# A change to a kernel

A Trainium2 kernel in Tile for eight cores. Each change is traced through the code before it is run; then its result is given, and at the end why.

## The inputs

From the reference program:

~~~python
D_MODEL = 1024
BATCH = 1
SEQ = 512
DEPTH = 2
HEAD_DIM = 64
ROPE_THETA = 10000.0
GRID_W = 64
EPS = 1e-6
NEG_INF = -1e30
A_HEADS = 8
A_KV_HEADS = 2
A_BLOCK = 128
LRU_WIDTH = 512
LRU_BLOCKS = 8
LRU_BLOCK_W = LRU_WIDTH // LRU_BLOCKS
LRU_C = 8.0
CONV_W = 4
CONV_LEFT = 2
C_HEADS = 8
C_KV_HEADS = 2
C_HALF_WINDOW = 128
C_BLOCK = 128
D_PATTERNS = ((128, 1), (512, 4), (2048, 16))
D_GROUPS = 3
D_HEADS = 4
D_BLOCK = 64
N_BRANCH = 4
MLP_HIDDEN = 4 * D_MODEL
IN_SIZES = (
    A_HEADS * HEAD_DIM, A_KV_HEADS * HEAD_DIM, A_KV_HEADS * HEAD_DIM,
    LRU_WIDTH, LRU_WIDTH,
    C_HEADS * HEAD_DIM, C_KV_HEADS * HEAD_DIM, C_KV_HEADS * HEAD_DIM,
    D_GROUPS * D_HEADS * HEAD_DIM, D_GROUPS * D_HEADS * HEAD_DIM, D_GROUPS * D_HEADS * HEAD_DIM,
    N_BRANCH * D_MODEL,
)
N_IN = sum(IN_SIZES)
kernel_name = "hybrid_parallel_gated_encoder"
_drawn_inputs = setup_float32
def setup_float32(seed: int = 0) -> dict:
    key = jax.random.key(0)
    ks = jax.random.split(key, 20)
    f32 = jnp.float32
    def nrm(k, shape, scale):
        return jax.random.normal(k, shape, f32) * scale
    a0 = jax.random.uniform(ks[9], (DEPTH, 2, LRU_WIDTH), f32, 0.9, 0.999)
    p = a0 ** (1.0 / LRU_C)
    lru_lambda = jnp.log(p) - jnp.log1p(-p)
    return {
        "x": nrm(ks[0], (BATCH, SEQ, D_MODEL), 1.0),
        "norm_mix_g": 1.0 + nrm(ks[1], (DEPTH, D_MODEL), 0.02),
        "w_in": nrm(ks[2], (DEPTH, D_MODEL, N_IN), D_MODEL ** -0.5),
        "gate_bias": nrm(ks[3], (DEPTH, N_BRANCH, D_MODEL), 0.02),
        "qk_norm_g": 1.0 + nrm(ks[4], (DEPTH, 2, HEAD_DIM), 0.02),
        "conv_w": nrm(ks[5], (DEPTH, CONV_W, LRU_WIDTH), CONV_W ** -0.5),
        "conv_b": nrm(ks[6], (DEPTH, LRU_WIDTH), 0.02),
        "lru_gate_w": nrm(ks[7], (DEPTH, 2, 2, LRU_BLOCKS, LRU_BLOCK_W, LRU_BLOCK_W), LRU_BLOCK_W ** -0.5),
        "lru_gate_b": nrm(ks[8], (DEPTH, 2, 2, LRU_WIDTH), 0.02),
        "lru_lambda": lru_lambda,
        "sink_logit": nrm(ks[10], (DEPTH, C_HEADS), 1.0),
        "w_proj_a": nrm(ks[11], (DEPTH, A_HEADS * HEAD_DIM, D_MODEL), (A_HEADS * HEAD_DIM) ** -0.5),
        "w_proj_b": nrm(ks[12], (DEPTH, LRU_WIDTH, D_MODEL), LRU_WIDTH ** -0.5),
        "w_proj_c": nrm(ks[13], (DEPTH, C_HEADS * HEAD_DIM, D_MODEL), (C_HEADS * HEAD_DIM) ** -0.5),
        "w_proj_d": nrm(ks[14], (DEPTH, D_HEADS * HEAD_DIM, D_MODEL), (D_HEADS * HEAD_DIM) ** -0.5),
        "w_out": nrm(ks[15], (DEPTH, D_MODEL, D_MODEL), D_MODEL ** -0.5),
        "norm_mlp_g": 1.0 + nrm(ks[16], (DEPTH, D_MODEL), 0.02),
        "w_mlp1": nrm(ks[17], (DEPTH, D_MODEL, MLP_HIDDEN), D_MODEL ** -0.5),
        "w_mlp2": nrm(ks[18], (DEPTH, MLP_HIDDEN, D_MODEL), MLP_HIDDEN ** -0.5),
        "norm_final_g": 1.0 + nrm(ks[19], (D_MODEL,), 0.02),
    }
def setup_float32(seed=0):
    import zlib
    import numpy as np
    out = dict(_drawn_inputs(seed))
    spreads = {}
    factors = {'gate_bias': 8.0,
     'qk_norm_g': 8.0,
     'lru_gate_b': 8.0,
     'sink_logit': 8.0,
     'norm_final_g': 2.871}
    for name, (base, spread) in spreads.items():
        noise = np.random.default_rng([zlib.crc32(name.encode()), seed]).standard_normal(out[name].shape)
        drawn = base * np.exp(spread * noise) if base else spread * noise
        out[name] = __import__('jax').numpy.asarray(drawn.astype(out[name].dtype))
    for name, factor in factors.items():
        out[name] = (out[name] * factor).astype(out[name].dtype)
    return out
def setup_inputs():
    return {k: jnp.asarray(v).astype(jnp.bfloat16) for k, v in setup_float32(0).items()}
~~~

## The kernel

This version passes the check below. Parts that the changes do not touch are left out, as marked.

~~~python
import numpy as np
import ml_dtypes
import concourse.bass as bass
from concourse import mybir
BF = mybir.dt.bfloat16
F32 = mybir.dt.float32
ALU = mybir.AluOpType
AF = mybir.ActivationFunctionType
AX = mybir.AxisListType
GROUPS = [list(range(8))]
CORES = ("core_a", "core_b", "hbm")
NEG = -1e30
EPS = 1e-6
I0 = (0, 16, 48, 64)
VEC = dict(gbias=0, qkg=8, convw=10, convb=18, lgb=20, lam=24)
NVEC = 26
def input_shard_spec():
    return {
        "x": (None, CORES, None),
        "gate_bias": (None, None, CORES),
        "conv_w": (None, None, CORES),
        "conv_b": (None, CORES),
# ... lines 23 to 33 left out
def _rope(pos, dim):
    inv = 10000.0 ** (-np.arange(0, dim, 2, dtype=np.float64) / dim)
    ang = pos.astype(np.float64)[:, None] * inv[None, :]
    return np.cos(ang).T, np.sin(ang).T
# ... lines 38 to 40 left out
    cc, cs = _rope(t % 64, 32)
    sc, ss = _rope(t, 64)
# ... lines 43 to 46 left out
    def qk(c, s):
        return np.stack([np.concatenate([c * 0.125, c], 0), np.concatenate([s * 0.125, s], 0)], 1)
# ... lines 49 to 58 left out
        pc, ps = s_c[:, tt], s_s[:, tt]
# ... lines 60 to 62 left out
    def rot(kind):
        m = np.zeros((64, 64))
        if kind == "a":
            pairs = [(o + u, o + 16 + u) for o in (0, 32) for u in range(16)]
        else:
            pairs = [(u, 32 + u) for u in range(32)]
        for x1, x2 in pairs:
            m[x2, x1] = -1.0
            m[x1, x2] = 1.0
        return m
# ... lines 73 to 79 left out
    def neg(valid):
        return np.where(valid, 0.0, NEG)
# ... lines 82 to 94 left out
def kernel(tc, ins, outs):
# ... lines 96 to 98 left out
    V, S, G, T = nc.vector, nc.scalar, nc.gpsimd, nc.tensor
# ... lines 100 to 103 left out
    cpool = tc.tile_pool(name="const", bufs=1)
    wpool = tc.tile_pool(name="weights", bufs=1)
    apool = tc.tile_pool(name="acts", bufs=1)
    pmm = tc.tile_pool(name="pmm", bufs=4, space=bass.MemoryType.PSUM)
    pbig = tc.tile_pool(name="pbig", bufs=2, space=bass.MemoryType.PSUM)
    E = mybir.EngineType
    order = tc.manual_schedule(engines={E.SP, E.Activation, E.PE, E.DVE})
    ppar = T.partition_id() % 2
    with cpool as cp, wpool as wp, apool as ap, pmm as pm, pbig as pb, order:
        def ct(shape, dt, name):
            return cp.tile(list(shape), dt, name=name)
        def mm(shape=(128, 512), dt=F32, name="mm"):
            return pm.tile(list(shape), dt, name=name, tag="mm")
        def big():
            return pb.tile([128, 2, 512], F32, name="sbig", tag="sbig")
        def at(shape, dt, name, tag=None, bufs=None):
            return ap.tile(list(shape), dt, name=name, tag=tag or name, **({"bufs": bufs} if bufs else {}))
        def dep(later, first):
            tc.add_manual_dep(later.ins, first.ins.name, mybir.DependencyInfo(
                mybir.DependencyClass.Sync, mybir.DependencyReason.DATA), reason="pace loads")
# ... lines 124 to 128 left out
        S.dma_start(out=mats[:], in_=tabs["mats"][:, :, :])
# ... lines 130 to 132 left out
        ident, _, blk, _, _, r_s = (mats[:, j, :] for j in range(6))
        W = []
        w_in = ins["w_in"]
        for l in range(2):
            W.append({
                "in": wp.tile([128, 8, 1600], BF, name=f"win{l}"),
                "ab": wp.tile([128, 8, 128], BF, name=f"wab{l}"),
                "cd": wp.tile([128, 8, 128], BF, name=f"wcd{l}"),
            })
        hd, kv, dh, gd = pid * 64, (pid // 4) * 64, (pid // 2) * 64, pid * 128
        GATE = [(1088 + 128 * b, 128, 4864 + 1024 * b, gd) for b in range(4)]
        WIN = [
# ... lines 145 to 154 left out
        def queue_in(l, a=0, b=None):
            wv = w_in[l].rearrange("(k p) c -> p k c", p=128)
            for dst, n, base, step in WIN[a:b]:
                pend.append((W[l]["in"][:, :, dst:dst + n], wv[:, :, bass.ds(step + base, n)]))
        def queue_proj(l):
            for key, lo, nm in (("ab", 0, "w_proj_a"), ("ab", 64, "w_proj_b"), ("cd", 0, "w_proj_c")):
                pend.append((W[l][key][lo:lo + 64, :, :], ins[nm][l].rearrange("(r p) c -> p r c", p=64)))
            pend.append((W[l]["cd"][64:128, 0:4, :], ins["w_proj_d"][l].rearrange("(r p) c -> p r c", p=64)))
        def queue_rest(l):
            wo = wp.tile([128, 8, 1024], BF, name="wo", tag="wo")
            w1 = wp.tile([128, 8, 512], BF, name="w1", tag="w1")
            w2 = wp.tile([128, 4, 1024], BF, name="w2", tag="w2")
            for t, nm, step in ((wo, "w_out", 2), (w1, "w_mlp1", 4), (w2, "w_mlp2", 2)):
                src = ins[nm][l].rearrange("(k p) c -> p k c", p=128)
                for k in range(0, t.shape[1], step):
                    pend.append((t[:, k:k + step, :], src[:, k:k + step, :]))
            W[l].update(wo=wo, w1=w1, w2=w2)
        def load(n, after=None):
            for j in range(min(n, len(pend))):
                dst, src = pend.pop(0)
                d = nc.sync.dma_start(out=dst, in_=src)
                if after is not None and j == 0:
                    dep(d, after)
# ... lines 178 to 191 left out
        def vload(key, off, n, src, lo=0, hi=128):
            r0 = VEC[key] + off
            pend.append((vraw[r0:r0 + n, lo:hi], src))
        def vecs(key, n):
            return vec[:, VEC[key]:VEC[key] + n]
# ... lines 197 to 208 left out
        gw = ct([128, 2, 2, 128], BF, "gw")
        G.memset(gw[:], 0.0)
        tab_a = ct([128, 2, 512], F32, "tab_a")
        tab_c = ct([128, 2, 512], BF, "tab_c")
        tk0 = ct([128, 2, 4, 64], BF, "tk0")
        par = pid % 2
        td = ct([128, 4, 256], BF, "td")
# ... lines 216 to 239 left out
        def col(val, name):
            t = ct([128, 1], F32, name)
            V.memset(t[:], val)
            return t
        tiny = col(1e-30, "tiny")
        lnhalf = col(float(np.log(0.5)), "lnhalf")
        qz = [ct([128, 256], BF, f"qz{g}") for g in range(2)]
# ... lines 247 to 251 left out
        sink = ct([128, 2], F32, "sink")
        lgbh = ct([128, 4], F32, "lgbh")
        gbh = ct([128, 8], F32, "gbh")
        sp4 = ct([128, 2], F32, "sp4")
        sp4n = ct([128, 2], F32, "sp4n")
        sp8n = ct([128, 2], F32, "sp8n")
        dg = ct([128, 2, 2, 128], BF, "dg")
        convw, convb, qkg = vecs("convw", 8), vecs("convb", 2), vecs("qkg", 2)
# ... lines 260 to 284 left out
        def exchange(dst_all, parts):
            with tc.collective(replica_groups=GROUPS, shared_outs=dst_all, sems=len(parts)) as cc:
                incs = []
                for j, (dst, src, kw) in enumerate(parts):
                    incs.append(cc.remote_dma_broadcast_einops(dst, src, remote_sem=cc.sems[j], **kw))
                for j, (dst, src, kw) in enumerate(parts):
                    cc.wait_inc(cc.sems[j], incs[j], acquire=[dst])
        def warm(n):
            ps = mm(name="warm")
            for _ in range(n):
                T.matmul(ps[:], ident, mats[:, 0:4, :], start=True, stop=True)
        REP = dict(repeat="R p f -> S p R f")
        REPK = dict(repeat="R p k t -> S p k R t")
        HALF = (slice(0, 256), slice(256, 512))
        KO = [(c, i, 4 * (i // 2) + 2 * c + i % 2) for c in range(2) for i in range(4)]
        def sumsq(x, parts):
            ssq = at([128, 2], F32, "ssq")
            for c, sl in enumerate(parts):
                junk = at([128, 512], BF, "junk", tag="sq")
                S.activation(junk[:, sl], x[:, sl], AF.Square, accum_out=ssq[:, c:c + 1])
            ps = mm((128, 1), F32, "ps_ssq")
            for c in range(len(parts)):
                T.matmul(ps[:], pair[:], ssq[:, c:c + 1], start=(c == 0), stop=(c == len(parts) - 1))
            return ps
        def rstd_of(x, parts=HALF):
            ps = sumsq(x, parts)
            ms = at([128, 1], F32, "ms")
            V.tensor_scalar(ms[:], ps[:], EPS, None, op0=ALU.add)
            r = at([128, 1], F32, "rstd")
            G.tensor_tensor(r[:], ms[:], mhalf[:], op=ALU.pow)
            return r
        mhalf = col(-0.5, "mhalf")
        def hq(t, c):
            return t[:, 2 * c:2 * c + 2, :].rearrange("p q (h t) -> p h q t", h=2)
        def chunk_t(x, c, j, l, dt, idm):
            pt = mm((128, 2, 128), dt, "pt")
            for q in range(2):
                T.transpose(pt[:, q, :], x[:, 256 * c + 128 * q:256 * c + 128 * q + 128], idm)
            src = pt[:].rearrange("p q (h t) -> p h q t", h=2)
            g = gains[:, j, l, :, 2 * c:2 * c + 2].unsqueeze(3).broadcast_to([128, 2, 2, 64])
            return src, g
        def v4(t):
            return t.rearrange("p (h q) t -> p h q t", h=2)
# ... lines 328 to 384 left out
        ACT_ONLY = {mybir.EngineType.Activation}
        L, R = slice(0, 64), slice(64, 128)
        def layer(l, x):
# ... lines 388 to 396 left out
            warm(3)
            def pace(n, ins_):
                load(n, ins_)
            def proj(c0, n, name, src=None):
                ps = mm((n, 512), F32, name)
                for c, i, k in KO:
                    T.matmul(ps[:], win[:, k, c0:c0 + n], hn[c][:, i, :], start=(c == 0 and i == 0), stop=(c == 1 and i == 3))
                return ps
            def proj_par(c0, n, name):
                ps = mm((n, 256), F32, name)
                for c, i, k in KO:
                    mv = hn[c][:, i, :].rearrange("p (i b q) -> p q b i", b=2, q=2)[:, bass.ds(ppar, 1)].rearrange("p q b i -> p (q b) i")
                    T.matmul(ps[:], win[:, k, c0:c0 + n], mv, start=(c == 0 and i == 0), stop=(c == 1 and i == 3))
                return ps
            def accum(ps, c0, src, cs, first, last, n=128):
                for c in cs:
                    for i in range(4):
                        k = 4 * (i // 2) + 2 * c + i % 2
                        T.matmul(ps[:], win[:, k, c0:c0 + n], src[c][:, i, :], start=(first and c == 0 and i == 0), stop=(last and c == 1 and i == 3))
            psa = mm(name="qka")
            accum(psa, 0, hn, (0, 1), True, False)
            for c in range(2):
                V.tensor_tensor(hn[c], hn[c], rbc.unsqueeze(1).broadcast_to([128, 4, 512]), op=ALU.mult)
            bxy, qkc = mm(name="bxy"), mm(name="qkc")
            accum(bxy, 256, hn, (0,), True, False)
            accum(qkc, 128, hn, (0,), True, False)
            accum(bxy, 256, hn, (1,), False, True)
            accum(qkc, 128, hn, (1,), False, True)
            V.tensor_copy(xpad[L, 2:514], bxy[L, :])
            S.activation(xpad[R, 0:512], bxy[L, :], AF.Copy)
            yv = at([128, 512], BF, "yv")
            V.tensor_copy(yv[R, :], bxy[R, :])
            y2 = at([128, 512], BF, "y2")
            gy = y2
            G.tensor_tensor(y2[R], yv[R], yv[R], op=ALU.mult)
            G.tensor_scalar(y2[R], y2[R], 0.044715, 1.0, op0=ALU.mult, op1=ALU.add)
            G.tensor_tensor(y2[R], y2[R], yv[R], op=ALU.mult)
            def rope(ps, cs, sn, outs_):
                n, f = ps.shape[0], ps.shape[1]
                t = at([n, f], BF, "re", bufs=3)
                S.activation(t[:], ps[:], AF.Copy)
                a1 = at([n, f], BF, "rope1", bufs=2)
                G.tensor_tensor(a1[:], t[:], cs, op=ALU.mult)
                def turn():
                    pr = mm((n, f), F32, "rot")
                    T.matmul(pr[:], r_s[0:n, 0:n], t[:], start=True, stop=True)
                    def fin():
                        a2_ = at([n, f], BF, "rope2")
                        V.tensor_tensor(a2_[:], pr[:], sn, op=ALU.mult)
                        res = []
                        for nm, sl in outs_:
                            if isinstance(nm, str):
                                o = at([sl.stop - sl.start, f], BF, nm)[:]
                            else:
                                o = nm[sl, :]
                            V.tensor_tensor(o, a1[sl, :], a2_[sl, :], op=ALU.add)
                            res.append(o)
                        return res
                    return fin
                return turn
            accum(psa, 0, hl, (0,), False, False)
            psc = mm(name="conv")
            for t in range(2):
                T.matmul(psc[:], dg[:, l, t, :], xpad[:, t:t + 512], start=(t == 0), stop=(t == 1))
            turn = rope(qkc, tab_c[:, 0, :], tab_c[:, 1, :], [("qc", L), ("kc", R)])
            xc = at([128, 512], BF, "xc")
            S.activation(xc[L, :], psc[L, :], AF.Identity, bias=convb[L, l:l + 1])
            V.tensor_scalar(xc[R, ::-1], psc[R, :], convb[R, l:l + 1], None, op0=ALU.add)
            accum(psa, 0, hl, (1,), False, True)
            psg = []
            for g in range(2):
                ps = mm(name="lg")
                T.matmul(ps[:], gw[:, l, g], xc[:], start=True, stop=True)
                psg.append(ps)
            def tanh_g(g):
                tg = at([128, 512], F32, f"tg{g}")
                S.activation(tg[:], psg[g][:], AF.Tanh, scale=0.5, bias=lgbh[:, 2 * l + g:2 * l + g + 1])
                return tg
            sq = at([128, 512], BF, "sq")
            S.activation(sq[:], psa[:], AF.Square)
            th0 = tanh_g(0)
            fin = turn()
            qc, kc = fin()
            ty = at([128, 512], F32, "lru_t")
            S.activation(ty[:], th0[:], AF.Tanh, scale=sp4[:, l:l + 1], bias=sp4[:, l:l + 1])
            a2 = at([128, 512], F32, "lru_a2")
            S.activation(a2[:], th0[:], AF.Exp, scale=sp8n[:, l:l + 1], bias=sp8n[:, l:l + 1])
            V.scalar_tensor_tensor(a2[:], a2[:], 1.0, ty[:], op0=ALU.add, op1=ALU.mult)
            qs = at([128, 512], F32, "qs")
            S.activation(qs[:], psa[:], AF.Copy, scale=qkg[:, l:l + 1])
            th1 = tanh_g(1)
            t1 = at([128, 512], F32, "t1")
            G.tensor_tensor(t1[:], qs[:], tab_a[:, 0, :], op=ALU.mult)
            vs = at([128, 4, 4, 64], BF, "vs")
            kt = vs[:, :, 3, :]
            vps = []
            def values(n2):
                ps = mm((128, 2, 256), F32, "vps")
                for u_ in range(2):
                    n = 2 * n2 + u_
                    for c, i, k in KO:
                        T.matmul(ps[:, u_, :], hn[c][:, i, 128 * n:128 * n + 128], win[:, k, 384:640], start=(c == 0 and i == 0), stop=(c == 1 and i == 3))
                vps.append(ps)
            def values_out(n2):
                return S.activation(vs[:, 2 * n2:2 * n2 + 2].rearrange("p n b e -> p n (b e)"), vps[n2][:], AF.Copy)
            q12p = proj_par(704, 128, "q12ps")
            k12p = proj_par(832, 128, "k12ps")
            pss = mm(name="pss")
            T.matmul(pss[:], ident, rb[:, 1, :], start=True, stop=False)
            T.matmul(pss[:], blk, sq[:], start=False, stop=True)
            prt = mm(name="rota")
            T.matmul(prt[:], ra[:], qs[:], start=True, stop=True)
            S.activation(a2[:], a2[:], AF.Ln, bias=tiny[:])
            rs = at([128, 512], F32, "rs")
            S.activation(rs[:], pss[:], AF.Ln, scale=1.0 / 64)
            pace(1, S.activation(rs[:], rs[:], AF.Exp, scale=-0.5))
            q0p = proj_par(640, 64, "q0ps")
            B_ = slice(0, 128)
            turn0 = rope(q0p, td[L, 0, :], td[L, 1, :], [("q0", L)])
            turn1 = rope(q12p, td[:, 0, :], td[:, 1, :], [(qz[0], L), (qz[1], R)])
            turn2 = rope(k12p, td[:, 2, :], td[:, 3, :], [("k12", B_)])
            V.tensor_tensor(qs[:], prt[:], tab_a[:, 1, :], op=ALU.mult)
            V.tensor_tensor(t1[:], t1[:], qs[:], op=ALU.add)
            gt = at([128, 4, 512], BF, "gt")
            gps = {}
            def gate(b):
                gps[b] = proj(1088 + 128 * b, 128, "gps")
            def gate_out(b):
                return S.activation(gt[:, b, :], gps[b][:], AF.Tanh, scale=0.5, bias=gbh[:, 4 * l + b:4 * l + b + 1])
            if l == 0:
                V.tensor_copy(sink[:], sinkr[:])
            def recip_diag(ls, n, name):
                ri = at([128, n], F32, name + "r")
                V.reciprocal(ri[:], ls[:])
                d = at([128, n, 128], BF, name)
                for j in range(n):
                    V.tensor_scalar(d[:, j, :], ident, ri[:, j:j + 1], None, op0=ALU.mult)
                return d
            def kbs_of(n):
                return [kb for kb in (n - 1, n, n + 1) if 0 <= kb < 4]
            mcx = at([128, 4], F32, "mcx")
            nmc = at([128, 4], F32, "nmc")
            pc = at([128, 4, 384], BF, "pc")
            lc = at([128, 4], F32, "lc")
            sc = []
            for n2 in range(2):
                sp = big()
                sc.append(sp)
                for u_ in range(2):
                    n = 2 * n2 + u_
                    kbs = kbs_of(n)
                    w_ = 128 * len(kbs)
                    T.matmul(sp[:, u_, 0:w_], qc[:, 128 * n:128 * n + 128], kc[:, 128 * kbs[0]:128 * kbs[0] + w_], start=True, stop=False)
                    edge = [kb for kb in kbs if kb != n]
                    for kb in edge:
                        mo = 128 * (kb - n) + 256
                        o = 128 * (kb - kbs[0])
                        T.matmul(sp[:, u_, o:o + 128], ident, mskc[:, mo:mo + 128], start=False, stop=(kb == edge[-1]))
            for n in range(4):
                w_ = 128 * len(kbs_of(n))
                V.tensor_reduce(mcx[:, n:n + 1], sc[n // 2][:, n % 2, 0:w_], axis=AX.X, op=ALU.max)
            V.tensor_scalar(nmc[:], mcx[:], sink[:, l:l + 1], -1.0, op0=ALU.max, op1=ALU.mult)
            V.tensor_tensor(t1[:], t1[:], rs[:], op=ALU.mult)
            values(0)
            fins = [t() for t in (turn0, turn1, turn2)]
            values(1)
            es = at([128, 4], F32, "es")
            S.activation(es[:], nmc[:], AF.Exp, bias=sink[:, l:l + 1])
            qa = at([128, 512], BF, "qa")
            ka = at([128, 512], BF, "ka")
            kl = at([64, 512], BF, "kl")
            S.activation(ka[R], t1[R], AF.Copy)
            S.activation(qa[L], t1[L], AF.Copy)
            G.tensor_copy(ka[L], ka[R])
            V.tensor_tensor(kl[:], t1[R], ka[R], op=ALU.subtract)
            V.tensor_tensor(qa[R], t1[L], qa[L], op=ALU.subtract)
            def exp_c(n):
                w_ = 128 * len(kbs_of(n))
                return S.activation(pc[:, n, 0:w_], sc[n // 2][:, n % 2, 0:w_], AF.Exp, bias=nmc[:, n:n + 1], accum_out=lc[:, n:n + 1])
            exp_c(0)
            pace(2, exp_c(1))
            exp_c(2)
            pace(1, exp_c(3))
            values_out(0)
            pace(2, values_out(1))
            (q0,), _, (k12,) = (f() for f in fins)
            V.tensor_tensor(lc[:], lc[:], es[:], op=ALU.add)
            dc = recip_diag(lc, 4, "dc")
            ka1 = at([128, 4, 64], BF, "ka1")
            G.tensor_tensor(ka1[:], kt, tk0[:, 0], op=ALU.mult)
            ka2 = at([128, 4, 64], BF, "ka2", tag="rope2")
            V.tensor_tensor(ka2[:].rearrange("p n (h e) -> p n h e", h=2), kt.rearrange("p n (h e) -> p n h e", h=2)[:, :, ::-1, :],
                            tk0[:, 1].rearrange("p n (h e) -> p n h e", h=2), op=ALU.mult)
            V.tensor_tensor(ka1[:], ka1[:], ka2[:], op=ALU.add)
            a = at([128, 512], F32, "lru_a")
            S.activation(a[:], th0[:], AF.Exp, scale=sp4n[:, l:l + 1], bias=sp4n[:, l:l + 1])
            sr = at([128, 512], BF, "sr", tag="lru_t")
            S.activation(sr[:], a2[:], AF.Exp, scale=0.5, bias=lnhalf[:])
            xs = at([128, 512], BF, "xs")
            G.tensor_tensor(xs[:], xc[:], sr[:], op=ALU.mult)
            S.activation(y2[R], y2[R], AF.Tanh, scale=0.7978845608028654)
            ma = at([128, 4], F32, "ma")
            nma = at([128, 4], F32, "nma")
            pa = at([128, 4, 512], BF, "pa")
            la = at([128, 4], F32, "la")
            sa = []
            for n2 in range(2):
                sp = big()
                sa.append(sp)
                h2_ = slice(2 * n2, 2 * n2 + 2)
                for u_ in range(2):
                    ns = slice(256 * n2 + 128 * u_, 256 * n2 + 128 * u_ + 128)
                    T.matmul(sp[:, u_, :], qa[:, ns], ka[:], start=True, stop=False)
                    T.matmul(sp[:, u_, :], qa[L, ns], kl[:], start=False, stop=True)
                V.tensor_reduce(ma[:, h2_], sp[:], axis=AX.X, op=ALU.max)
                V.tensor_scalar(nma[:, h2_], ma[:, h2_], -1.0, None, op0=ALU.mult)
            def exp_a(n):
                return S.activation(pa[:, n, :], sa[n // 2][:, n % 2, :], AF.Exp, bias=nma[:, n:n + 1], accum_out=la[:, n:n + 1])
            exp_a(0)
            pace(2, exp_a(1))
            vtp = proj_par(960, 128, "vtps")
            vt = at([128, 256], BF, "vt")
            pct = at([128, 4, 3, 128], BF, "pct")
            def turn_c(n):
                m = len(kbs_of(n))
                pt = mm((128, 3, 128), F32, "ptp")
                for j in range(m):
                    T.matmul(pt[:, j, :], pc[:, n, 128 * j:128 * j + 128], dc[:, n, :], start=True, stop=True)
                if n % 2:
                    V.tensor_copy(pct[:, n, 0:m], pt[:, 0:m])
                else:
                    S.activation(pct[:, n, 0:m], pt[:, 0:m], AF.Copy)
            def val_c(n):
                kbs = kbs_of(n)
                for j, kb in enumerate(kbs):
                    T.matmul(poc[:, 128 * n:128 * n + 128], vs[:, kb, 1, :], pct[:, n, j, :], start=(j == 0), stop=(j == len(kbs) - 1))
            pkt = mm((64, 4, 128), BF, "pkt")
            for n in range(4):
                T.transpose(pkt[:, n, :], ka1[:, n, :], ident)
            k0 = at([64, 512], BF, "k0")
            V.tensor_copy(k0[:], pkt[:].rearrange("p n t -> p (n t)"))
            turn_c(0)
            turn_c(1)
            exp_a(2)
            pace(2, exp_a(3))
            V.tensor_copy(vt[:], vtp[:])
            turn_c(2)
            turn_c(3)
            da = recip_diag(la, 4, "da")
            poc = mm((64, 512), F32, "poc")
            for n in range(4):
                val_c(n)
            md = at([128, 2], F32, "md")
            md2 = at([128, 2], F32, "md2")
            nmd = at([128, 2], F32, "nmd")
            s0 = big()
            s1 = mm((128, 2, 256), F32, "s1")
            T.matmul(s1[:], ident, msk12[:].rearrange("p (g b) i -> p g (b i)", g=2), start=True, stop=False)
            for g in range(2):
                for b in range(2):
                    bs = slice(128 * b, 128 * b + 128)
                    T.matmul(s1[:, g, bs], qz[g][:, bs], k12[:, bs], start=False, stop=(g == 1 and b == 1))
                T.matmul(s0[:, g, :], ident, msk0[:, g, :], start=True, stop=False)
            for b in range(2):
                T.matmul(s0[:, b, :], q0[:, 128 * b:128 * b + 128], k0[:], start=False, stop=True)
            V.tensor_reduce(md2[:], s1[:].rearrange("p g (b i) -> p b g i", b=2), axis=AX.XY, op=ALU.max)
            V.tensor_reduce(md[:], s0[:], axis=AX.X, op=ALU.max)
            V.tensor_tensor(md[:], md[:], md2[:], op=ALU.max)
            V.tensor_scalar(nmd[:], md[:], -1.0, None, op0=ALU.mult)
            ld = at([128, 2], F32, "ld")
            ld2 = at([128, 2], F32, "ld2")
            p0 = at([128, 2, 512], BF, "p0", tag="tg0")
            p12 = at([128, 2, 2, 128], BF, "p12")
            def exp_d(b):
                S.activation(p12[:, b], s1[:, :, 128 * b:128 * b + 128], AF.Exp, bias=nmd[:, b:b + 1], accum_out=ld2[:, b:b + 1])
                return S.activation(p0[:, b, :], s0[:, b, :], AF.Exp, bias=nmd[:, b:b + 1], accum_out=ld[:, b:b + 1])
            pat = at([128, 4, 4, 128], BF, "pat")
            def turn_a(n, e):
                pt = mm((128, 4, 128), F32, "ptp")
                for kb in range(4):
                    T.matmul(pt[:, kb, :], pa[:, n, 128 * kb:128 * kb + 128], da[:, n, :], start=True, stop=True)
                if e:
                    V.tensor_copy(pat[:, n], pt[:])
                else:
                    S.activation(pat[:, n], pt[:], AF.Copy)
            turn_a(0, 0)
            yc = at([64, 512], BF, "yc")
            S.activation(yc[:], poc[:], AF.Copy)
            turn_a(1, 0)
            gate(0)
            exp_d(0)
            exp_d(1)
            u = th1
            V.scalar_tensor_tensor(u[:], th1[:], 1.0, xs[:], op0=ALU.add, op1=ALU.mult)
            turn_a(2, 1)
            turn_a(3, 1)
            h = at([128, 512], BF, "lru_h", tag="xc")
            V.tensor_tensor(ld[:], ld[:], ld2[:], op=ALU.add)
            dd = recip_diag(ld, 2, "dd")
            V.tensor_tensor_scan(h[:], a[:], u[:], 0.0, op0=ALU.mult, op1=ALU.add)
            gate(1)
            pace(2, gate_out(0))
            v12 = at([128, 2, 128], BF, "v12")
            ps = mm((128, 2, 128), BF, "v12ps")
            for b in range(2):
                T.transpose(ps[:, b, :], vt[:, 128 * b:128 * b + 128], ident)
            pt0 = mm((128, 4, 2, 64), F32, "ptp")
            pt1 = mm((128, 2, 2, 128), F32, "ptp")
            for b in range(2):
                for kb in range(4):
                    T.matmul(pt0[:, kb, b, :], p0[:, b, 128 * kb:128 * kb + 128], dd[:, b, I0[kb]:I0[kb] + 64], start=True, stop=True)
                for g in range(2):
                    T.matmul(pt1[:, b, g, :], p12[:, b, g, :], dd[:, b, :], start=True, stop=True)
            pace(2, gate_out(1))
            pd0 = at([128, 4, 2, 64], BF, "pd0")
            S.activation(pd0[:], pt0[:], AF.Copy)
            V.tensor_copy(v12[:], ps[:])
            pd1 = at([128, 2, 2, 128], BF, "pd1")
            V.tensor_copy(pd1[:], pt1[:])
            poa = mm((64, 512), F32, "poa")
            for kb in range(4):
                T.matmul(poa[:], vs[:, kb, 0, :], pat[:, :, kb, :], start=(kb == 0), stop=(kb == 3))
            psh = mm(name="hsum")
            T.matmul(psh[R, :], mats[:, 0, 0:64], h[:], start=True, stop=False)
            T.matmul(psh[R, :], mats[:, 0, 64:128], h[:, ::-1], start=False, stop=True)
            V.scalar_tensor_tensor(gy[R], y2[R], 1.0, yv[R], op0=ALU.add, op1=ALU.mult)
            yb = at([128, 512], BF, "yb", tag="sq")
            V.scalar_tensor_tensor(yb[R, :], psh[R, :], 0.5, gy[R, :], op0=ALU.mult, op1=ALU.mult)
            ya = at([64, 512], BF, "ya")
            S.activation(ya[:], poa[:], AF.Copy)
            pod = mm((128, 2, 128), F32, "pod")
            for b in range(2):
                for g in range(2):
                    T.matmul(pod[R, b, :], v12[:, b, 64 * g:64 * g + 64], pd1[:, b, g, :], start=(g == 0), stop=False)
                for kb in range(4):
                    T.matmul(pod[R, b, I0[kb]:I0[kb] + 64], vs[:, kb, 2, :], pd0[:, kb, b, :], start=False, stop=(kb == 3))
            yd = at([128, 256], BF, "yd", tag="vt")
            V.tensor_copy(yd[R, :], pod[R].rearrange("p b i -> p (b i)"))
            gate(2)
            pace(2, gate_out(2))
            yab = at([128, 8, 512], BF, "yab", tag="b1")
            ycd = at([128, 8, 512], BF, "ycd", tag="b2")
            exchange([yab[:], ycd[:]], [
                (ycd[L], yc[:], REP),
                (yab[R], yb[R, :], REP),
                (yab[L], ya[:], REP),
                (ycd[R, :, 0:256], yd[R, :], REP),
            ])
            gate(3)
            gate_out(3)
            mt = at([128, 4, 512], BF, "mt", tag="pa")
            def merge(pairs, pre=None):
                ps = {b: mm(name="pj") for b in pairs}
                for r in range(8):
                    for b in pairs:
                        wt, yt = (wab, yab) if b < 2 else (wcd, ycd)
                        s = (L, R, L, R)[b]
                        if b < 3:
# ... lines 755 to 836 left out
        fin = at([128, 2, 256], BF, "fin", tag="mg")
# ... lines 838 to 849 left out
~~~

## The check

Each version is built for the chip and then run in the instruction-level simulator with its race detector on. The run must end, and the outputs must be finite and agree with the reference within bounds. A version can fail by a data race, a semaphore race, a deadlock, NaN or inf, wrong values, a read of memory that it has not written, or a refusal by the build. The simulator fills memory that was never written with NaN and refuses most reads of bytes that still belong to an earlier tile. Tile gives a tile its slot at its first write; tiles of one tag take their slots in the order in which the code first writes them, while other ready work may be reordered; a deadlock over slots is found when the kernel is built.

## Change 1, to the kernel above

~~~diff
--- before.py
+++ after.py
@@ -428,13 +428,14 @@
             V.tensor_copy(yv[R, :], bxy[R, :])
             y2 = at([128, 512], BF, "y2")
             gy = y2
-            G.tensor_tensor(y2[R], yv[R], yv[R], op=ALU.mult)
-            G.tensor_scalar(y2[R], y2[R], 0.044715, 1.0, op0=ALU.mult, op1=ALU.add)
-            G.tensor_tensor(y2[R], y2[R], yv[R], op=ALU.mult)
-            def rope(ps, cs, sn, outs_):
+            accum(psa, 0, hl, (0, 1), False, True)
+            def rope(ps, cs, sn, outs_, on_act=False):
                 n, f = ps.shape[0], ps.shape[1]
                 t = at([n, f], BF, "re", bufs=3)
-                S.activation(t[:], ps[:], AF.Copy)
+                if on_act:
+                    S.activation(t[:], ps[:], AF.Copy)
+                else:
+                    V.tensor_copy(t[:], ps[:])
                 a1 = at([n, f], BF, "rope1", bufs=2)
                 G.tensor_tensor(a1[:], t[:], cs, op=ALU.mult)
                 def turn():
@@ -454,75 +455,33 @@
                         return res
                     return fin
                 return turn
-            accum(psa, 0, hl, (0,), False, False)
             psc = mm(name="conv")
             for t in range(2):
                 T.matmul(psc[:], dg[:, l, t, :], xpad[:, t:t + 512], start=(t == 0), stop=(t == 1))
-            turn = rope(qkc, tab_c[:, 0, :], tab_c[:, 1, :], [("qc", L), ("kc", R)])
-            xc = at([128, 512], BF, "xc")
-            S.activation(xc[L, :], psc[L, :], AF.Identity, bias=convb[L, l:l + 1])
-            V.tensor_scalar(xc[R, ::-1], psc[R, :], convb[R, l:l + 1], None, op0=ALU.add)
-            accum(psa, 0, hl, (1,), False, True)
-            psg = []
-            for g in range(2):
-                ps = mm(name="lg")
-                T.matmul(ps[:], gw[:, l, g], xc[:], start=True, stop=True)
-                psg.append(ps)
-            def tanh_g(g):
-                tg = at([128, 512], F32, f"tg{g}")
-                S.activation(tg[:], psg[g][:], AF.Tanh, scale=0.5, bias=lgbh[:, 2 * l + g:2 * l + g + 1])
-                return tg
+            turn = rope(qkc, tab_c[:, 0, :], tab_c[:, 1, :], [("qc", L), ("kc", R)], True)
+            fin = turn()
             sq = at([128, 512], BF, "sq")
             S.activation(sq[:], psa[:], AF.Square)
-            th0 = tanh_g(0)
-            fin = turn()
-            qc, kc = fin()
-            ty = at([128, 512], F32, "lru_t")
-            S.activation(ty[:], th0[:], AF.Tanh, scale=sp4[:, l:l + 1], bias=sp4[:, l:l + 1])
-            a2 = at([128, 512], F32, "lru_a2")
-            S.activation(a2[:], th0[:], AF.Exp, scale=sp8n[:, l:l + 1], bias=sp8n[:, l:l + 1])
-            V.scalar_tensor_tensor(a2[:], a2[:], 1.0, ty[:], op0=ALU.add, op1=ALU.mult)
             qs = at([128, 512], F32, "qs")
             S.activation(qs[:], psa[:], AF.Copy, scale=qkg[:, l:l + 1])
-            th1 = tanh_g(1)
             t1 = at([128, 512], F32, "t1")
             G.tensor_tensor(t1[:], qs[:], tab_a[:, 0, :], op=ALU.mult)
-            vs = at([128, 4, 4, 64], BF, "vs")
-            kt = vs[:, :, 3, :]
-            vps = []
-            def values(n2):
-                ps = mm((128, 2, 256), F32, "vps")
-                for u_ in range(2):
-                    n = 2 * n2 + u_
-                    for c, i, k in KO:
-                        T.matmul(ps[:, u_, :], hn[c][:, i, 128 * n:128 * n + 128], win[:, k, 384:640], start=(c == 0 and i == 0), stop=(c == 1 and i == 3))
-                vps.append(ps)
-            def values_out(n2):
-                return S.activation(vs[:, 2 * n2:2 * n2 + 2].rearrange("p n b e -> p n (b e)"), vps[n2][:], AF.Copy)
-            q12p = proj_par(704, 128, "q12ps")
-            k12p = proj_par(832, 128, "k12ps")
+            xc = at([128, 512], BF, "xc")
+            V.tensor_scalar(xc[L, :], psc[L, :], convb[L, l:l + 1], None, op0=ALU.add)
+            V.tensor_scalar(xc[R, ::-1], psc[R, :], convb[R, l:l + 1], None, op0=ALU.add)
+            qc, kc = fin()
             pss = mm(name="pss")
             T.matmul(pss[:], ident, rb[:, 1, :], start=True, stop=False)
             T.matmul(pss[:], blk, sq[:], start=False, stop=True)
             prt = mm(name="rota")
             T.matmul(prt[:], ra[:], qs[:], start=True, stop=True)
-            S.activation(a2[:], a2[:], AF.Ln, bias=tiny[:])
             rs = at([128, 512], F32, "rs")
             S.activation(rs[:], pss[:], AF.Ln, scale=1.0 / 64)
             pace(1, S.activation(rs[:], rs[:], AF.Exp, scale=-0.5))
-            q0p = proj_par(640, 64, "q0ps")
-            B_ = slice(0, 128)
-            turn0 = rope(q0p, td[L, 0, :], td[L, 1, :], [("q0", L)])
-            turn1 = rope(q12p, td[:, 0, :], td[:, 1, :], [(qz[0], L), (qz[1], R)])
-            turn2 = rope(k12p, td[:, 2, :], td[:, 3, :], [("k12", B_)])
             V.tensor_tensor(qs[:], prt[:], tab_a[:, 1, :], op=ALU.mult)
             V.tensor_tensor(t1[:], t1[:], qs[:], op=ALU.add)
-            gt = at([128, 4, 512], BF, "gt")
-            gps = {}
-            def gate(b):
-                gps[b] = proj(1088 + 128 * b, 128, "gps")
-            def gate_out(b):
-                return S.activation(gt[:, b, :], gps[b][:], AF.Tanh, scale=0.5, bias=gbh[:, 4 * l + b:4 * l + b + 1])
+            q12p = proj_par(704, 128, "q12ps")
+            B_ = slice(0, 128)
             if l == 0:
                 V.tensor_copy(sink[:], sinkr[:])
             def recip_diag(ls, n, name):
@@ -552,53 +511,71 @@
                         mo = 128 * (kb - n) + 256
                         o = 128 * (kb - kbs[0])
                         T.matmul(sp[:, u_, o:o + 128], ident, mskc[:, mo:mo + 128], start=False, stop=(kb == edge[-1]))
-            for n in range(4):
+            def max_c(n):
                 w_ = 128 * len(kbs_of(n))
                 V.tensor_reduce(mcx[:, n:n + 1], sc[n // 2][:, n % 2, 0:w_], axis=AX.X, op=ALU.max)
-            V.tensor_scalar(nmc[:], mcx[:], sink[:, l:l + 1], -1.0, op0=ALU.max, op1=ALU.mult)
+            def exp_c(n):
+                w_ = 128 * len(kbs_of(n))
+                return S.activation(pc[:, n, 0:w_], sc[n // 2][:, n % 2, 0:w_], AF.Exp, bias=nmc[:, n:n + 1], accum_out=lc[:, n:n + 1])
             V.tensor_tensor(t1[:], t1[:], rs[:], op=ALU.mult)
-            values(0)
-            fins = [t() for t in (turn0, turn1, turn2)]
-            values(1)
-            es = at([128, 4], F32, "es")
-            S.activation(es[:], nmc[:], AF.Exp, bias=sink[:, l:l + 1])
             qa = at([128, 512], BF, "qa")
             ka = at([128, 512], BF, "ka")
             kl = at([64, 512], BF, "kl")
             S.activation(ka[R], t1[R], AF.Copy)
             S.activation(qa[L], t1[L], AF.Copy)
+            turn1 = rope(q12p, td[:, 0, :], td[:, 1, :], [(qz[0], L), (qz[1], R)])
+            max_c(0)
+            max_c(1)
             G.tensor_copy(ka[L], ka[R])
             V.tensor_tensor(kl[:], t1[R], ka[R], op=ALU.subtract)
+            max_c(2)
+            max_c(3)
+            V.tensor_scalar(nmc[:], mcx[:], sink[:, l:l + 1], -1.0, op0=ALU.max, op1=ALU.mult)
             V.tensor_tensor(qa[R], t1[L], qa[L], op=ALU.subtract)
-            def exp_c(n):
-                w_ = 128 * len(kbs_of(n))
-                return S.activation(pc[:, n, 0:w_], sc[n // 2][:, n % 2, 0:w_], AF.Exp, bias=nmc[:, n:n + 1], accum_out=lc[:, n:n + 1])
+            k12p = proj_par(832, 128, "k12ps")
+            q0p = proj_par(640, 64, "q0ps")
+            turn2 = rope(k12p, td[:, 2, :], td[:, 3, :], [("k12", B_)])
+            turn0 = rope(q0p, td[L, 0, :], td[L, 1, :], [("q0", L)])
+            psg = []
+            for g in range(2):
+                ps = mm(name="lg")
+                T.matmul(ps[:], gw[:, l, g], xc[:], start=True, stop=True)
+                psg.append(ps)
+            def tanh_g(g):
+                tg = at([128, 512], F32, f"tg{g}")
+                S.activation(tg[:], psg[g][:], AF.Tanh, scale=0.5, bias=lgbh[:, 2 * l + g:2 * l + g + 1])
+                return tg
+            es = at([128, 4], F32, "es")
+            S.activation(es[:], nmc[:], AF.Exp, bias=sink[:, l:l + 1])
             exp_c(0)
-            pace(2, exp_c(1))
+            exp_c(1)
+            th0 = tanh_g(0)
             exp_c(2)
-            pace(1, exp_c(3))
-            values_out(0)
-            pace(2, values_out(1))
-            (q0,), _, (k12,) = (f() for f in fins)
-            V.tensor_tensor(lc[:], lc[:], es[:], op=ALU.add)
-            dc = recip_diag(lc, 4, "dc")
-            ka1 = at([128, 4, 64], BF, "ka1")
-            G.tensor_tensor(ka1[:], kt, tk0[:, 0], op=ALU.mult)
-            ka2 = at([128, 4, 64], BF, "ka2", tag="rope2")
-            V.tensor_tensor(ka2[:].rearrange("p n (h e) -> p n h e", h=2), kt.rearrange("p n (h e) -> p n h e", h=2)[:, :, ::-1, :],
-                            tk0[:, 1].rearrange("p n (h e) -> p n h e", h=2), op=ALU.mult)
-            V.tensor_tensor(ka1[:], ka1[:], ka2[:], op=ALU.add)
-            a = at([128, 512], F32, "lru_a")
-            S.activation(a[:], th0[:], AF.Exp, scale=sp4n[:, l:l + 1], bias=sp4n[:, l:l + 1])
-            sr = at([128, 512], BF, "sr", tag="lru_t")
-            S.activation(sr[:], a2[:], AF.Exp, scale=0.5, bias=lnhalf[:])
-            xs = at([128, 512], BF, "xs")
-            G.tensor_tensor(xs[:], xc[:], sr[:], op=ALU.mult)
-            S.activation(y2[R], y2[R], AF.Tanh, scale=0.7978845608028654)
+            pace(2, exp_c(3))
+            th1 = tanh_g(1)
+            fins = [turn1()]
+            vs = at([128, 4, 4, 64], BF, "vs")
+            kt = vs[:, :, 3, :]
+            vps = []
+            def values(n2):
+                ps = mm((128, 2, 256), F32, "vps")
+                for u_ in range(2):
+                    n = 2 * n2 + u_
+                    for c, i, k in KO:
+                        T.matmul(ps[:, u_, :], hn[c][:, i, 128 * n:128 * n + 128], win[:, k, 384:640], start=(c == 0 and i == 0), stop=(c == 1 and i == 3))
+                vps.append(ps)
+            def values_out(n2):
+                return S.activation(vs[:, 2 * n2:2 * n2 + 2].rearrange("p n b e -> p n (b e)"), vps[n2][:], AF.Copy)
+            values(0)
+            pace(1, values_out(0))
+            fins += [turn2(), turn0()]
             ma = at([128, 4], F32, "ma")
             nma = at([128, 4], F32, "nma")
             pa = at([128, 4, 512], BF, "pa")
             la = at([128, 4], F32, "la")
+            _, (k12,), (q0,) = (f() for f in fins)
+            V.tensor_tensor(lc[:], lc[:], es[:], op=ALU.add)
+            dc = recip_diag(lc, 4, "dc")
             sa = []
             for n2 in range(2):
                 sp = big()
@@ -612,40 +589,50 @@
                 V.tensor_scalar(nma[:, h2_], ma[:, h2_], -1.0, None, op0=ALU.mult)
             def exp_a(n):
                 return S.activation(pa[:, n, :], sa[n // 2][:, n % 2, :], AF.Exp, bias=nma[:, n:n + 1], accum_out=la[:, n:n + 1])
+            ty = at([128, 512], F32, "lru_t")
+            S.activation(ty[:], th0[:], AF.Tanh, scale=sp4[:, l:l + 1], bias=sp4[:, l:l + 1])
+            values(1)
             exp_a(0)
-            pace(2, exp_a(1))
-            vtp = proj_par(960, 128, "vtps")
-            vt = at([128, 256], BF, "vt")
+            exp_a(1)
+            pace(2, values_out(1))
+            exp_a(2)
+            pace(1, exp_a(3))
+            a2 = at([128, 512], F32, "lru_a2")
+            S.activation(a2[:], th0[:], AF.Exp, scale=sp8n[:, l:l + 1], bias=sp8n[:, l:l + 1])
+            ka1 = at([128, 4, 64], BF, "ka1")
+            G.tensor_tensor(ka1[:], kt, tk0[:, 0], op=ALU.mult)
+            ka2 = at([128, 4, 64], BF, "ka2", tag="rope2")
+            V.tensor_tensor(ka2[:].rearrange("p n (h e) -> p n h e", h=2), kt.rearrange("p n (h e) -> p n h e", h=2)[:, :, ::-1, :],
+                            tk0[:, 1].rearrange("p n (h e) -> p n h e", h=2), op=ALU.mult)
+            V.tensor_tensor(ka1[:], ka1[:], ka2[:], op=ALU.add)
+            v12p = mm((128, 2, 128), F32, "v12ps")
+            for b in range(2):
+                for c, i, k in KO:
+                    st = hn[c][:, i, :].rearrange("p (i b q) -> p b q i", b=2, q=2)[:, b, bass.ds(ppar, 1)].rearrange("p q i -> p (q i)")
+                    T.matmul(v12p[:, b, :], st, win[:, k, 960:1088], start=(c == 0 and i == 0), stop=(c == 1 and i == 3))
+            v12 = at([128, 2, 128], BF, "v12")
             pct = at([128, 4, 3, 128], BF, "pct")
             def turn_c(n):
                 m = len(kbs_of(n))
                 pt = mm((128, 3, 128), F32, "ptp")
                 for j in range(m):
                     T.matmul(pt[:, j, :], pc[:, n, 128 * j:128 * j + 128], dc[:, n, :], start=True, stop=True)
-                if n % 2:
-                    V.tensor_copy(pct[:, n, 0:m], pt[:, 0:m])
-                else:
-                    S.activation(pct[:, n, 0:m], pt[:, 0:m], AF.Copy)
+                V.tensor_copy(pct[:, n, 0:m], pt[:, 0:m])
             def val_c(n):
                 kbs = kbs_of(n)
                 for j, kb in enumerate(kbs):
                     T.matmul(poc[:, 128 * n:128 * n + 128], vs[:, kb, 1, :], pct[:, n, j, :], start=(j == 0), stop=(j == len(kbs) - 1))
+            turn_c(0)
+            turn_c(1)
             pkt = mm((64, 4, 128), BF, "pkt")
             for n in range(4):
                 T.transpose(pkt[:, n, :], ka1[:, n, :], ident)
             k0 = at([64, 512], BF, "k0")
             V.tensor_copy(k0[:], pkt[:].rearrange("p n t -> p (n t)"))
-            turn_c(0)
-            turn_c(1)
-            exp_a(2)
-            pace(2, exp_a(3))
-            V.tensor_copy(vt[:], vtp[:])
+            da = recip_diag(la, 4, "da")
+            V.scalar_tensor_tensor(a2[:], a2[:], 1.0, ty[:], op0=ALU.add, op1=ALU.mult)
             turn_c(2)
             turn_c(3)
-            da = recip_diag(la, 4, "da")
-            poc = mm((64, 512), F32, "poc")
-            for n in range(4):
-                val_c(n)
             md = at([128, 2], F32, "md")
             md2 = at([128, 2], F32, "md2")
             nmd = at([128, 2], F32, "nmd")
@@ -663,6 +650,19 @@
             V.tensor_reduce(md[:], s0[:], axis=AX.X, op=ALU.max)
             V.tensor_tensor(md[:], md[:], md2[:], op=ALU.max)
             V.tensor_scalar(nmd[:], md[:], -1.0, None, op0=ALU.mult)
+            poc = mm((64, 512), F32, "poc")
+            for n in range(4):
+                val_c(n)
+            S.activation(a2[:], a2[:], AF.Ln, bias=tiny[:])
+            a = at([128, 512], F32, "lru_a")
+            S.activation(a[:], th0[:], AF.Exp, scale=sp4n[:, l:l + 1], bias=sp4n[:, l:l + 1])
+            sr = at([128, 512], BF, "sr", tag="lru_t")
+            S.activation(sr[:], a2[:], AF.Exp, scale=0.5, bias=lnhalf[:])
+            G.tensor_tensor(y2[R], yv[R], yv[R], op=ALU.mult)
+            G.tensor_scalar(y2[R], y2[R], 0.044715, 1.0, op0=ALU.mult, op1=ALU.add)
+            G.tensor_tensor(y2[R], y2[R], yv[R], op=ALU.mult)
+            xs = at([128, 512], BF, "xs")
+            G.tensor_tensor(xs[:], xc[:], sr[:], op=ALU.mult)
             ld = at([128, 2], F32, "ld")
             ld2 = at([128, 2], F32, "ld2")
             p0 = at([128, 2, 512], BF, "p0", tag="tg0")
@@ -670,7 +670,15 @@
             def exp_d(b):
                 S.activation(p12[:, b], s1[:, :, 128 * b:128 * b + 128], AF.Exp, bias=nmd[:, b:b + 1], accum_out=ld2[:, b:b + 1])
                 return S.activation(p0[:, b, :], s0[:, b, :], AF.Exp, bias=nmd[:, b:b + 1], accum_out=ld[:, b:b + 1])
+            exp_d(0)
+            exp_d(1)
             pat = at([128, 4, 4, 128], BF, "pat")
+            gt = at([128, 4, 512], BF, "gt")
+            gps = {}
+            def gate(b):
+                gps[b] = proj(1088 + 128 * b, 128, "gps")
+            def gate_out(b):
+                return S.activation(gt[:, b, :], gps[b][:], AF.Tanh, scale=0.5, bias=gbh[:, 4 * l + b:4 * l + b + 1])
             def turn_a(n, e):
                 pt = mm((128, 4, 128), F32, "ptp")
                 for kb in range(4):
@@ -679,27 +687,23 @@
                     V.tensor_copy(pat[:, n], pt[:])
                 else:
                     S.activation(pat[:, n], pt[:], AF.Copy)
-            turn_a(0, 0)
             yc = at([64, 512], BF, "yc")
+            turn_a(0, 1)
+            turn_a(1, 1)
             S.activation(yc[:], poc[:], AF.Copy)
-            turn_a(1, 0)
             gate(0)
-            exp_d(0)
-            exp_d(1)
             u = th1
             V.scalar_tensor_tensor(u[:], th1[:], 1.0, xs[:], op0=ALU.add, op1=ALU.mult)
-            turn_a(2, 1)
-            turn_a(3, 1)
+            turn_a(2, 0)
+            turn_a(3, 0)
             h = at([128, 512], BF, "lru_h", tag="xc")
             V.tensor_tensor(ld[:], ld[:], ld2[:], op=ALU.add)
             dd = recip_diag(ld, 2, "dd")
             V.tensor_tensor_scan(h[:], a[:], u[:], 0.0, op0=ALU.mult, op1=ALU.add)
-            gate(1)
-            pace(2, gate_out(0))
-            v12 = at([128, 2, 128], BF, "v12")
-            ps = mm((128, 2, 128), BF, "v12ps")
-            for b in range(2):
-                T.transpose(ps[:, b, :], vt[:, 128 * b:128 * b + 128], ident)
+            S.activation(y2[R], y2[R], AF.Tanh, scale=0.7978845608028654)
+            poa = mm((64, 512), F32, "poa")
+            for kb in range(4):
+                T.matmul(poa[:], vs[:, kb, 0, :], pat[:, :, kb, :], start=(kb == 0), stop=(kb == 3))
             pt0 = mm((128, 4, 2, 64), F32, "ptp")
             pt1 = mm((128, 2, 2, 128), F32, "ptp")
             for b in range(2):
@@ -707,31 +711,30 @@
                     T.matmul(pt0[:, kb, b, :], p0[:, b, 128 * kb:128 * kb + 128], dd[:, b, I0[kb]:I0[kb] + 64], start=True, stop=True)
                 for g in range(2):
                     T.matmul(pt1[:, b, g, :], p12[:, b, g, :], dd[:, b, :], start=True, stop=True)
-            pace(2, gate_out(1))
             pd0 = at([128, 4, 2, 64], BF, "pd0")
             S.activation(pd0[:], pt0[:], AF.Copy)
-            V.tensor_copy(v12[:], ps[:])
             pd1 = at([128, 2, 2, 128], BF, "pd1")
             V.tensor_copy(pd1[:], pt1[:])
-            poa = mm((64, 512), F32, "poa")
-            for kb in range(4):
-                T.matmul(poa[:], vs[:, kb, 0, :], pat[:, :, kb, :], start=(kb == 0), stop=(kb == 3))
+            V.tensor_copy(v12[:], v12p[:])
+            ya = at([64, 512], BF, "ya")
+            S.activation(ya[:], poa[:], AF.Copy)
             psh = mm(name="hsum")
             T.matmul(psh[R, :], mats[:, 0, 0:64], h[:], start=True, stop=False)
             T.matmul(psh[R, :], mats[:, 0, 64:128], h[:, ::-1], start=False, stop=True)
             V.scalar_tensor_tensor(gy[R], y2[R], 1.0, yv[R], op0=ALU.add, op1=ALU.mult)
             yb = at([128, 512], BF, "yb", tag="sq")
             V.scalar_tensor_tensor(yb[R, :], psh[R, :], 0.5, gy[R, :], op0=ALU.mult, op1=ALU.mult)
-            ya = at([64, 512], BF, "ya")
-            S.activation(ya[:], poa[:], AF.Copy)
+            gate(1)
+            pace(2, gate_out(0))
             pod = mm((128, 2, 128), F32, "pod")
             for b in range(2):
                 for g in range(2):
                     T.matmul(pod[R, b, :], v12[:, b, 64 * g:64 * g + 64], pd1[:, b, g, :], start=(g == 0), stop=False)
                 for kb in range(4):
                     T.matmul(pod[R, b, I0[kb]:I0[kb] + 64], vs[:, kb, 2, :], pd0[:, kb, b, :], start=False, stop=(kb == 3))
-            yd = at([128, 256], BF, "yd", tag="vt")
+            yd = at([128, 256], BF, "yd")
             V.tensor_copy(yd[R, :], pod[R].rearrange("p b i -> p (b i)"))
+            pace(2, gate_out(1))
             gate(2)
             pace(2, gate_out(2))
             yab = at([128, 8, 512], BF, "yab", tag="b1")
~~~

### Trace

1. Hunks in order.
 - Hunk 1: drops the early Pool work on `y2`, merges the two `hl` calls of `accum(psa, ...)`, and gives `rope` an `on_act` switch.
 - Hunk 2: reorders `turn`, `sq`, `qs` and `xc`, puts `xc[L]` on the Vector engine, and moves the `lg`, `values`, `gate` and q0/k12 work later.
 - Hunk 3: adds `max_c`, places `k12p`, `q0p`, `lg`, the `exp_c`/tanh mix and `values(0)`, and orders `fins` as turn1, turn2, turn0.
 - Hunk 4: moves `ty`, `values(1)`, `a2` and `ka1`, and replaces `vtp`/`vt` with `v12p`, a float32 `mm` tile.
 - Hunk 5: moves `poc` behind `s1`, then `Ln`, `a`, `sr`, the `y2` chain and `xs`.
 - Hunks 6 and 7: place `exp_d` and the gate helpers earlier, and swap which engine copies out `turn_a`.
 - Hunks 7 and 8: move `poa` before `pt0`/`pt1`, `v12` after `pd1`, `gate_out(0)` after `yb`; `yd` gets its own tag.

2. Is `psa` still one accumulation? `accum(psa, 0, hn, (0, 1), True, False)` starts it at c=0, i=0. The merged `hl` call runs c=0 then c=1 with first False and stops at c=1, i=3. The same 16 products are added. Closed.

3. Are the new operands legal? `V.tensor_scalar(xc[L, :], psc[L, :], ...)` and the Vector copies in `rope` have one PSUM input and an SBUF bf16 output, allowed for that engine. Pool gets only SBUF operands (`yv`, `y2`, `xc`, `sr`).

4. Do the new `fins` match their names? `[turn1()]` then `[turn2(), turn0()]`, unpacked as `_, (k12,), (q0,)`. turn1 returns two items into `_`; the others return one each. Closed.

5. Does `v12p` hold what the transposes gave? Previously `vt` was [channel, 256 tokens] and each 128-token block was transposed to [token, channel]. Now the stationary operand is `hn` with tokens for block b in (q, i) order. `proj_par` ordered `q b i` then `(q b) i` after `bass.ds(ppar, 1)`, so with q of size 1 column 128·b+i is the same token. `win[:, k, 960:1088]` is the moving operand. The output is [token, 128 channels]. It matches.

6. Shared SBUF tags. `re` has 3 buffers: uses are qkc, turn1, turn2, turn0; the fourth needs qkc's copy, read by the early `rot` matmul and Pool product. `rope1` has 2: turn0's `a1` waits for turn1's `fin` on Vector, which needs the turn1 `rot`. `p0` reuses `tg0` after `a`'s Exp, earlier on ScalarE. `sr` reuses `lru_t` after the Vector read of `ty`. `h` reuses `xc` after `xs`, through `u`. All close.

7. `y2` and `poc` order: the `y2` chain on Pool precedes `S.activation(y2[R], ...)`, and `gy` reads after that. `val_c` is first called after `poc = mm(...)`. `v12` is written by `V.tensor_copy(v12[:], v12p[:])` before `pod` reads it. Closed.

8. PSUM slots: `pmm` has `bufs=4`, and all `mm` tiles share tag `mm`. `pbig` takes 2 × 2 banks, so the eight banks are all used. PE, Activation and DVE are listed in `tc.manual_schedule(...)`, whose name indicates that code order holds on them. First trips: `psa`, `bxy`, `qkc`, `psc` fill four. `rot` takes `bxy`'s slot after `yv`; `pss` takes `qkc`'s after the ScalarE copy; `rota` takes `psa`'s after `qs`. No circular need.

9. Middle trip: `q12ps`, `k12ps`, `q0ps`, `lg0`; `lg1` needs `q12ps`, freed by the Vector copy of turn1. Then `rot1`, `vps0`, `rot2`, `rot0` take slots freed by the copies of k12 and q0, by `th0`, and by `th1`, `values_out(0)` or turn1's `fin`. `values(1)` needs one more: the Vector `fins` read the rots before anything that depends on `values(1)`. Closed.

10. From `v12p` on: its only reader is `V.tensor_copy(v12[:], v12p[:])`, now after the `pd1` copy, so one slot stays occupied. `ptp0`, `ptp1`, `pkt` take three; `ptp2`, `ptp3`, `s1`, `poc` follow as the Vector copies free slots. With `v12p`, `s1`, `poc` live, `turn_a(0)` takes the fourth, released by Vector. `exp_d` frees `s1` and `yc` frees `poc`, both before the ScalarE copies of `turn_a(2, 0)` and `turn_a(3, 0)`. No cycle yet.

11. Last trip: `gate(0)` takes a slot for `gps[0]`; its only reader `gate_out(0)` now stands after `yb`. After the `turn_a` copies `v12p` and `gps[0]` remain. `poa` takes the third; its reader is `S.activation(ya[:], poa[:], AF.Copy)`, after `S.activation(pd0[:], pt0[:], AF.Copy)`. `pt0` takes the fourth. Then, at b=0, PE writes four `pt0` products and reaches `T.matmul(pt1[:, b, g, :], ...)`, the first write of `pt1`, which needs a fifth slot.

12. Can any of the four be freed?
 - `pt0`: `pd0` reads all of it, including b=1, whose matmuls stand behind `pt1` b=0 on PE.
 - `poa`: `ya` stands behind `pd0` on ScalarE.
 - `gps[0]`: `gate_out(0)` stands behind `ya` on ScalarE.
 - `v12p`: its copy stands behind `V.tensor_copy(pd1[:], pt1[:])` on Vector, which reads `pt1`.
 Every release waits on `pt1`'s first write or on PE work behind it. The Trainium skill's engine page says ScalarE and VectorE queues are strict FIFO and matmuls stay in program order, so nothing on the chip breaks the cycle once issued so.

13. Did the earlier code have this count? There `gate_out(0)` preceded the block and `poa` followed it. Live tiles were `gps[1]`, the transposed `v12ps`, `pt0`, `pt1`: exactly four. The change makes five by holding `poa` across the block and a gate tile as before, with `v12p` held too.

14. Remaining places: `hsum`, `gate(1)`, `pod`, `gate(2)`, `gate(3)` come later and are not reached. `merge` is partly left out and does not bear on this. The data placements of steps 2 to 7 held.

15. Weighing: operands, values and tags close. The slot cycle at `pt1` does not depend on timing if the listed engines keep code order; only freedom to pull `gate_out(0)` or the `v12` copy forward would avoid it, and the manual schedule speaks against that. The forecast is a deadlock over the `mm` slots, found at build in layer 0.

Verdict before the run: it deadlocks (chance of passing: 9 in 100).

### Result

The version deadlocked.

~~~text
concourse.bass_interp.DeadlockException: Deadlock detected!
Tile ptp_724 (needed by I-729, InstMatmult from kernel.py::713) is waiting for a slot of tag 'mm' of pool 'pmm' (bufs=4); all of that tag's slots are held by gps_687, poa_718, ptp_723, v12ps_572.
If the tiles on a line above must be live at the same time, raise bufs= for their tag or give some of them another tag.
Core 0, ins I-730, InstMatmult from kernel.py::713 deadlocked waiting for instruction I-729, InstMatmult from kernel.py::713 to start in instruction I-730
Core 0, ins I-731, InstMatmult from kernel.py::711 deadlocked waiting for instruction I-730, InstMatmult from kernel.py::713 to start in instruction I-731
Core 0, ins I-732, InstMatmult from kernel.py::711 deadlocked waiting for instruction I-731, InstMatmult from kernel.py::711 to start in instruction I-732
Core 0, ins I-733, InstMatmult from kernel.py::711 deadlocked waiting for instruction I-731, InstMatmult from kernel.py::711 to start in instruction I-733
Core 0, ins I-735, InstMatmult from kernel.py::713 deadlocked waiting for instruction I-730, InstMatmult from kernel.py::713 to start in instruction I-735
Core 0, ins I-735, InstMatmult from kernel.py::713 deadlocked waiting for instruction I-734, InstMatmult from kernels/tile_own_e
~~~

## Trying a fix

Steps 11 and 12 found it: `ptp_724` is `pt1`, first written by I-729 at kernel.py::713, and the holders are `gps_687`, `poa_718`, `ptp_723` (`pt0`) and `v12ps_572`. The repair lets Vector release `v12p` before the `pd1` copy. The message is cut after I-735.

~~~diff
--- before.py
+++ after.py
@@ -714,7 +714,7 @@
             pd0 = at([128, 4, 2, 64], BF, "pd0")
             S.activation(pd0[:], pt0[:], AF.Copy)
+            V.tensor_copy(v12[:], v12p[:])
             pd1 = at([128, 2, 2, 128], BF, "pd1")
             V.tensor_copy(pd1[:], pt1[:])
-            V.tensor_copy(v12[:], v12p[:])
             ya = at([64, 512], BF, "ya")
             S.activation(ya[:], poa[:], AF.Copy)
~~~

The `v12` copy needs only `v12p`, complete long before, so `pt1` gets its slot. `hsum` then takes `pt0`'s after `pd0`; `gate(1)` and `pod` follow the releases by `ya`, `gate_out(0)` and `yb`. No tile is added. The main risk is hidden: the `pace` calls printed for a layer now sum to 13 loads against 16, and the left-out lines may depend on that count. A pass remains likely. Chance of passing: 77 in 100.

The patched version passed the check.

The run confirms that one earlier release on Vector is enough, and that the drop from 16 to 13 paced loads did not fail the check; the patched version was not run on a chip. By the count, `gate(1)` and `pod` need only the slots that the `pd1` copy and `ya` release; they need not wait for `gate_out(0)` or `yb`, as the forecast for the patch had it. The patch cures the fault. It gives up only the place of the `v12` copy behind the `pd1` copy, which now waits for it. By the count, `gate_out(0)` ahead of `pd0` on ScalarE would also do (not run).

## Why change 1 failed

The deciding rule fits the code and the message: a tile gives its slot back only after its last use, here its last reader, and under `tc.manual_schedule` nothing on a listed engine was pulled ahead of code order to free one. What protected the earlier kernel was order: `gate_out(0)` came before the `pt0`/`pt1` block and the `poa` matmuls after it, so `pt1` was the fourth live tile.

On a chip. The build stops while the instructions are being ordered, so no program exists and nothing reaches a chip.

The trace in hindsight. The verdict before the run was right. Steps 11 and 12 decided it, and step 13's count of four in the passing kernel is also correct.

Step 1 is false where it says that hunks 6 and 7 "place `exp_d` and the gate helpers earlier": the `gate` and `gate_out` definitions move later, from before the `sink` copy to after the `exp_d` calls. Only the `exp_d` calls move earlier.

Step 15 left open whether code order holds on the listed engines; the result settles that nothing pulled `gate_out(0)` or the `v12` copy forward, and the patched version shows that the second of these, moved ahead of the `pd1` copy in the code, suffices. Its "only" is too narrow: running `ya` ahead of `pd0` on ScalarE, or the b=1 `pt0` matmuls ahead of `pt1` on PE, would also have let a slot go. Its reading of `tc.manual_schedule` rested on the name. That it is layer 0 is likely, since the message does not say.

To carry over. When a reordering moves a PSUM tile's producer earlier or its only reader later, list the live tiles of that tag at each first write. If they hold every slot of the tag, check that at least one of them can be released without the new tile: where `tc.manual_schedule` lists the engine, neither its last reader, nor any write which that reader needs, may stand on its own engine behind work that needs the new tile.
